# A change to a kernel

A Trainium2 kernel in raw Bass. Each change is traced through the code before it is run; then its result is given, and at the end why.

## The inputs

From the reference program:

~~~python
D_MODEL = 1024
BATCH = 1
SEQ = 512
DEPTH = 2
DEC_BATCH = 8
DEC_SEQ = 8
PAST_LEN = 4096
PAGE_SIZE = 128
N_META = 16
N_MIXERS = 2
SC_WIDTH = 3
CF_WIDTH = 31
D_SC = D_MODEL
D_CF = D_MODEL
N_GROUPS = 4
EXPERTS_PER_GROUP = 8
N_EXPERTS = N_GROUPS * EXPERTS_PER_GROUP
TOP_K = 2
D_EXPERT = D_MODEL // 4
ALPHA = float((2 * DEPTH) ** 0.25)
BETA = float((8 * DEPTH) ** -0.25)
N_A = (DEPTH + 1) // 2
N_B = DEPTH // 2
LN_EPS = 1e-5
kernel_name = "hybrid_shortconv_conformer_hmoe_step"
_drawn_inputs = setup_inputs
def setup_inputs(seed: int = 0) -> dict:
    key = jax.random.key(seed)
    ks = jax.random.split(key, 32)
    f32 = jnp.float32
    nrm = lambda k, shape, s: jax.random.normal(k, shape, f32) * s
    d, F = D_MODEL, D_EXPERT
    return {
        "x_prompt": nrm(ks[0], (BATCH, SEQ, d), 1.0),
        "x_sample": nrm(ks[1], (DEC_BATCH, DEC_SEQ, d), 1.0),
        "state_conv_a": nrm(ks[2], (N_A, DEC_BATCH, SC_WIDTH - 1, D_SC), 1.0),
        "state_conv_b": nrm(ks[3], (N_B, DEC_BATCH, CF_WIDTH - 1, D_CF), 1.0),
        "meta_tokens": nrm(ks[4], (N_META, d), 1.0),
        "sc_w_in": nrm(ks[5], (N_A, d, 3 * D_SC), d ** -0.5),
        "sc_conv_w": nrm(ks[6], (N_A, SC_WIDTH, D_SC), SC_WIDTH ** -0.5),
        "sc_w_out": nrm(ks[7], (N_A, D_SC, d), BETA * D_SC ** -0.5),
        "cf_w_pw1": nrm(ks[8], (N_B, d, 2 * D_CF), d ** -0.5),
        "cf_b_pw1": nrm(ks[9], (N_B, 2 * D_CF), 0.02),
        "cf_conv_w": nrm(ks[10], (N_B, CF_WIDTH, D_CF), CF_WIDTH ** -0.5),
        "cf_conv_b": nrm(ks[11], (N_B, D_CF), 0.02),
        "cf_ln_g": 1.0 + nrm(ks[12], (N_B, D_CF), 0.02),
        "cf_ln_b": nrm(ks[13], (N_B, D_CF), 0.02),
        "cf_w_pw2": nrm(ks[14], (N_B, D_CF, d), BETA * D_CF ** -0.5),
        "cf_b_pw2": nrm(ks[15], (N_B, d), 0.02),
        "ln1_g": 1.0 + nrm(ks[16], (DEPTH, d), 0.02),
        "ln1_b": nrm(ks[17], (DEPTH, d), 0.02),
        "ln2_g": 1.0 + nrm(ks[18], (DEPTH, d), 0.02),
        "ln2_b": nrm(ks[19], (DEPTH, d), 0.02),
        "rt_group_w": nrm(ks[20], (DEPTH, d, N_GROUPS), d ** -0.5),
        "rt_group_b": nrm(ks[21], (DEPTH, N_GROUPS), 0.01),
        "rt_expert_w": nrm(ks[22], (DEPTH, d, N_EXPERTS), d ** -0.5),
        "rt_expert_b": nrm(ks[23], (DEPTH, N_EXPERTS), 0.01),
        "moe_w_gate": nrm(ks[24], (DEPTH, N_EXPERTS, d, F), d ** -0.5),
        "moe_w_up": nrm(ks[25], (DEPTH, N_EXPERTS, d, F), d ** -0.5),
        "moe_w_down": nrm(ks[26], (DEPTH, N_EXPERTS, F, d), BETA * F ** -0.5),
    }
def setup_inputs(seed=0):
    import zlib
    import numpy as np
    out = dict(_drawn_inputs(seed))
    spreads = {}
    factors = {'cf_conv_b': 5.497,
     'cf_ln_g': 17.641,
     'cf_ln_b': 37.373,
     'cf_b_pw2': 16.217,
     'rt_group_b': 114.414,
     'rt_expert_b': 6.693}
    for name, (base, spread) in spreads.items():
        noise = np.random.default_rng([zlib.crc32(name.encode()), seed]).standard_normal(out[name].shape)
        drawn = base * np.exp(spread * noise) if base else spread * noise
        out[name] = __import__('jax').numpy.asarray(drawn.astype(out[name].dtype))
    for name, factor in factors.items():
        out[name] = (out[name] * factor).astype(out[name].dtype)
    return out
~~~

## The kernel

This version passes the check below. Parts that the changes do not touch are left out, as marked.

~~~python
from contextlib import ExitStack
import concourse.bass as bass
from concourse import mybir
ALU = mybir.AluOpType
ACT = mybir.ActivationFunctionType
F32 = mybir.dt.float32
F32R = mybir.dt.float32r
I32 = mybir.dt.int32
U32 = mybir.dt.uint32
BF16 = mybir.dt.bfloat16
AX = mybir.AxisListType.X
P = 128
# ... lines 13 to 15 left out
def build_decoder_step(nc, x_prompt, x_sample, state_a, state_b, meta, sc_w_in, sc_conv_w, sc_w_out,
# ... lines 17 to 19 left out
    _, SEQ, D = x_prompt.shape
    NS, DS, _ = x_sample.shape
    META = meta.shape[0]
    DEPTH, E, _, F = w_gate.shape
    G = rg_w.shape[2]
    EG = E // G
    KA, KB = sc_conv_w.shape[1], cf_conv_w.shape[1]
    HA, HB = KA - 1, KB - 1
    NP = META + SEQ
    T = NP + NS * DS
    NT = -(-T // P)
    ROWS = [min(P, T - t * P) for t in range(NT)]
    C = D // P
    HALF = T // 2
    PH = NP - HALF
    assert NP > HALF and NP - (NT - 1) * P == META and T % 2 == 0 and HALF <= BANK
    WA = HA + NP
    LA = WA + NS * (HA + DS)
# ... lines 38 to 41 left out
    PAIRS = 2 * T
    R = P // 2
    TILES = (PAIRS - E) // R + E
    NDUO = -(-TILES // 2)
    CAP = -(-T // R)
    TAB = 56
    assert TILES + 4 <= TAB <= P and PAIRS > 4 * P and TAB % 2 == 0
    BLANK = 1 << 13
    assert BLANK > 2 * PAIRS
# ... lines 51 to 56 left out
    assert E % SLOTS == 0
    WIN_BLOCKS = 2
    PW_BLOCKS = 3
    DH = D // 2
    with ExitStack() as ctx:
        def sb(name, shape, dt=F32):
            return ctx.enter_context(nc.sbuf_tensor(name, shape, dt))
        def sem(name):
            return ctx.enter_context(nc.semaphore(name))
        ps = ctx.enter_context(nc.psum_tensor("ps", [P, 8, BANK], F32))
        B_TURN, B_RANK, B_LOGIT = 6, 4, 5
        B_GU, B_HIDT, B_Y = 0, 1, 2
# ... lines 69 to 74 left out
        ring = sb("ring", [P, SHARED * SLOT + C * T + DIAGS * P + C * SB])
        assert C * T + DIAGS * P + C * SB >= SLOT
        at = SHARED * SLOT
        mixT = ring[:, at:at + C * T].rearrange("p (c t) -> p c t", c=C)
        at += C * T
# ... lines 80 to 82 left out
        h = sb("h", [P, NT, D])
        KC = C // 2
        WORK = 4640
        ARENA = 2 * C * T + 4 * KC * P + WORK
        base = nc.sbuf_base
        arena = sb("arena", [P, ARENA])
        def rounded(name, shape, at):
            return nc.alloc_sbuf_tensor_at(name, shape, F32R, offset=base + 4 * at)
        hT_hi = rounded("hT_hi", [P, C, T], 0)
        hT_lo = rounded("hT_lo", [P, C, T], C * T)
        w_hi = rounded("w_hi", [P, 2, KC, P], 2 * C * T)
        w_lo = rounded("w_lo", [P, 2, KC, P], 2 * C * T + 2 * KC * P)
        work = arena[:, ARENA - WORK:ARENA]
        stage = sb("stage", [P, D])
        lnp = sb("lnp", [P, 2, D])
# ... lines 98 to 107 left out
        ones = sb("ones", [P, P])
        eps = sb("eps", [P, 1])
# ... lines 110 to 133 left out
        poshf = sb("poshf", [P, 2, 2 * NT])
        idt = sb("idt", [P, NDUO])
        yidx = sb("yidx", [P, NDUO], U32)
        xidx = sb("xidx", [P, NDUO], U32)
        now = sb("now", [P, 2], U32)
        spare = sb("spare", [P, 1])
        bn = sb("bn", [P, NT, 2, 6])
        mv = sb("mv", [P, NT, 2])
        sd = sb("sd", [P, NT, 2])
        u_in = [work[:, i * LA:(i + 1) * LA] for i in range(2)]
        c_sb = [work[:, 2 * LA + i * T:2 * LA + (i + 1) * T] for i in range(2)]
        acc_a = work[:, 2 * LA + 2 * T:2 * LA + 2 * T + LA - HA]
        hT = arena[:, 0:C * T].rearrange("p (c t) -> p c t", c=C)
        NG, WN = T // DS, HB + DS
        NPG = NP // DS
# ... lines 149 to 161 stand in the diff
        diags = [diag[:, i, :] for i in range(DIAGS)] + [arena[:, at + i * P:at + (i + 1) * P] for i in range(more)]
        PE_CONV = 5
        DVE_CONVS = [j for j in range(C) if j != PE_CONV]
        glu_of = {j: glu[i % 2] for i, j in enumerate(DVE_CONVS)} | {PE_CONV: glu[2]}
        window_of = {j: windows[i % 2] for i, j in enumerate(DVE_CONVS)}
        GATE_AT = 22
        GATES_IN = {j: (j + 1,) for j in range(PE_CONV - 1)} | {PE_CONV - 1: (PE_CONV, PE_CONV + 1)}
        GATES_IN |= {j: (j + 1,) for j in range(PE_CONV + 1, C - 1)}
        SUMS_AT = 25
        B_SUM, B_VAR = 2, 0
        SUMMED_EARLY = DVE_CONVS[:PE_CONV]
        assert C == 8
        NHB = NS * HB // 2
        hb_rows = stage[0:NHB]
        xT = work[:, D:2 * D].rearrange("p (k n) -> p k n", n=P)
        FK = F // P
        UNIT = 2 * 2 * F
        assert FK * D == 2 * UNIT and C == 8 and FK == 2
        NCH = C // 2
        at = 0
        w_gu = arena[:, at:at + 2 * NCH * UNIT].rearrange("p (x c n) -> p x c n", x=2, c=NCH)
        at += 2 * NCH * UNIT
        w_dn = arena[:, at:at + 2 * FK * D].rearrange("p (x k n) -> p x k n", x=2, k=FK)
        at += 2 * FK * D
        x_rows, xT_e, y_rows = [arena[:, at + i * D:at + (i + 1) * D] for i in range(3)]
        at += 3 * D
        silu_sb, hid, hidT = [arena[:, at + i * F:at + (i + 1) * F] for i in range(3)]
        assert at + 3 * F <= ARENA
        xT_e = xT_e.rearrange("p (k n) -> p k n", n=P)
        hidT = hidT.rearrange("p (k n) -> p k n", k=FK)
        tail = ring[:, SHARED * SLOT:SHARED * SLOT + 6 * D]
        picked = [tail[:, 2 * D * b:2 * D * (b + 1)] for b in range(3)] + [work[:, 2 * D * b:2 * D * (b + 1)] for b in range(2)]
        at = C * T
        gate_y = [[arena[:, at + (2 * t + c) * P:at + (1 + 2 * t + c) * P] for c in range(2)] for t in range(NT)]
        assert C * T + 2 * NT * P <= 2 * NCH * UNIT
        def z_bank(t):
            return (4, 0, 2)[t % 3]
        assert len(picked) == NT and C * T + DIAGS * P + C * SB >= 6 * D
# ... lines 200 to 206 left out
        assert NT * P + 2 * NT * NDUO <= 1536 and 3584 + 2 * NT * NDUO <= WORK
        LOW_IDS = 5
        assert 2 * T + 2 < 1 << (LOW_IDS + 8)
# ... lines 210 to 213 left out
        harows = work[0:NS * HA, 3 * P:3 * P + D]
        x_dram = nc.dram_tensor("x_rows_dram", (T, D), F32).ap()
        y_dram = nc.dram_tensor("y_rows_dram", (PAIRS, D), F32).ap()
# ... lines 217 to 220 left out
        def cln_g(j): return cvec[:, KA * C + 3 * C + j:KA * C + 3 * C + j + 1]
        def cln_b(j): return cvec[:, KA * C + 4 * C + j:KA * C + 4 * C + j + 1]
        def cf_tap(k, j): return cvec[:, NV + k * C + j:NV + k * C + j + 1]
        h_turn = h[:].rearrange("p t (q k) -> p t k q", k=C)
        def seqs(ap, width):
            return ap.rearrange("p (s w) -> p s w", w=width)
        h_loaded = [sem(f"h_loaded{t}") for t in range(NT)]
        rows_loaded = sem("rows_loaded")
        router_loaded = sem("router_loaded")
        lnp_loaded = sem("lnp_loaded")
        b2_loaded = sem("b2_loaded")
        x_stored = sem("x_stored")
        consts_made = sem("consts_made")
        iota_made = sem("iota_made")
        zeros_made = sem("zeros_made")
        rows_turned = sem("rows_turned")
        rows_act = sem("rows_act")
        w_hi_ready, w_lo_ready, w_used = sem("w_hi_ready"), sem("w_lo_ready"), sem("w_used")
# ... lines 239 to 245 stand in the diff
        h_turned = sem("h_turned")
        hT_act, hT_dve = sem("hT_act"), sem("hT_dve")
        q_done = sem("q_done")
        c_copied, cv_done, a_mixed = sem("c_copied"), sem("cv_done"), sem("a_mixed")
        kept = sem("kept")
        g_done = sem("g_done")
# ... lines 252 to 259 stand in the diff
        h_mul = sem("h_mul")
        var_ready, sd_ready, rstd_ready = sem("var_ready"), sem("sd_ready"), sem("rstd_ready")
        ln_gained, ln_done = sem("ln_gained"), sem("ln_done")
        logits_done, logits_read = sem("logits_done"), sem("logits_read")
        exp_in, exp_out = sem("exp_in"), sem("exp_out")
        cols_ready, cols_turned = sem("cols_ready"), sem("cols_turned")
        picks_ready, ranked, tab_ready = sem("picks_ready"), sem("ranked"), sem("tab_ready")
        places_ready, ids_turned, ids_ready = sem("places_ready"), sem("ids_turned"), sem("ids_ready")
        step_s = sem("dve_step")
        pool_step = sem("pool_step")
        L = range(DEPTH)
        x_loaded = [sem(f"x_loaded{l}") for l in L]
        x_turned = [sem(f"x_turned{l}") for l in L]
        xT_ready = [sem(f"xT_ready{l}") for l in L]
        silu_done = [sem(f"silu_done{l}") for l in L]
# ... lines 275 to 292 left out
        assert [len(v) for v in MIX_PLACES] == MIX_SLOTS
# ... lines 294 to 300 left out
        class Product:
            def __init__(self, index, n, col, pitch, frees):
                self.index, self.n, self.col, self.pitch, self.frees = index, n, col, pitch, frees
# ... lines 304 to 328 left out
        def record(engine, s, first=0, n=2):
# ... lines 330 to 335 left out
        def _(sp):
            given = [0] * SLOTS
            def load_mixer(n, pieces):
                for dst, src in pieces:
                    sp.dma_start(dst, src).then_inc(slot_loaded[place(n)], 16)
                    given[place(n)] += 16
            def mixer_pieces(layer, i):
                n = SEQ_MIX[layer] + i
                s = slot(n)
                if layer == 0 and i < NWIN:
                    w = WIN_BLOCKS * P
                    v = s[:, 0:C * 3 * w].rearrange("p (k g c) -> p k g c", k=C, g=3)
                    src = sc_w_in[0].rearrange("(p k) (g c) -> p k g c", k=C, g=3)
                    return [(v[:, :, to, :], src[:, :, g, i * w:(i + 1) * w]) for to, g in ((0, 1), (1, 2), (2, 0))]
                if layer == 1 and i < NPW:
                    nb = min(PW_BLOCKS, C - i * PW_BLOCKS)
                    v = s[:, 0:C * 2 * nb * P].rearrange("p (k g c) -> p k g c", k=C, g=2)
                    src = cf_w1[0].rearrange("(p k) (g c) -> p k g c", k=C, g=2)
                    c0 = i * PW_BLOCKS * P
                    return [(v[:, :, to, :], src[:, :, g, c0:c0 + nb * P]) for to, g in ((0, 1), (1, 0))]
# ... lines 356 to 359 left out
            def load_expert(layer, r, number=None):
# ... lines 361 to 369 left out
                for dst, src in ((s[:, 0:u], w_gate[layer, e1].rearrange("e (p k) f -> p (e k f)", k=C)),
                                 (s[:, u:2 * u], w_up[layer, e1].rearrange("e (p k) f -> p (e k f)", k=C)),
                                 (s[:, 2 * u:3 * u], w_down[layer, e1].rearrange("e (p k) d -> p (e k d)", k=FK))):
                    sp.dma_start(dst, src, **cond).then_inc(slot_loaded[r % SLOTS], 16)
# ... lines 374 to 377 left out
            def pass_on(n):
                sp.wait_ge(slot_loaded[place(n)], given[place(n)])
                sp.sem_inc(weights_ready, 1)
# ... lines 381 to 389 left out
            for layer in L:
# ... lines 391 to 420 left out
                with sp.Fori(1, E // SLOTS) as g:
                    for r in range(SLOTS):
# ... lines 423 to 425 left out
                        sp.sem_inc(weights_ready, 1)
# ... lines 427 to 444 left out
        def _(act):
# ... lines 446 to 456 left out
            def copy_hT(m):
                t, n = m % NT, ROWS[m % NT]
                act.wait_ge(h_turned, m + 1)
                for i in range(1 if m // NT % 2 else 2):
                    src = ps[:, turn_bank(m) + i, :].rearrange("p (k n) -> p k n", n=P)[:, :, 0:n]
                    if m // NT % 2:
                        last = nc.scalar.copy(xT[:, 0:KC, 0:n], src)
                    elif m >= NT:
                        last = nc.scalar.copy(hT[:, i * KC:(i + 1) * KC, t * P:t * P + n], src)
                    else:
                        last = nc.scalar.copy(hT_hi[:, i * KC:(i + 1) * KC, t * P:t * P + n], src)
                last.then_inc(hT_act, 1)
            def split_hi(p):
                act.wait_ge(weights_ready, p.n + 1)
                for c in range(2):
                    i = 2 * p.index + c
# ... lines 473 to 477 left out
            def deviation(m):
                t, n = m % NT, ROWS[m % NT]
                act.wait_ge(var_ready, m + 1)
                nc.scalar.activation(sd[0:n, t, 0:1], mv[0:n, t, 1:2], ACT.Sqrt, bias=eps[0:n, 0:1]).then_inc(sd_ready, 1)
# ... lines 482 to 489 left out
            def experts(l):
# ... lines 491 to 504 left out
                def body(s, first=False, final=False):
# ... lines 506 to 510 left out
                    nc.scalar.activation(silu_sb, ps[:, B_GU, 0:F], ACT.Silu).then_inc(silu_done[l], 1)
                    if not final:
                        copy_xT(s + 1)
                act.sem_inc(dn_ready[l], 1)
# ... lines 515 to 527 left out
            for p in PRODUCTS[0]:
                split_hi(p)
                if p.index == 1:
# ... lines 531 to 534 left out
                if 4 <= p.index < 4 + NT:
                    scale_h(p.index - 4, h_scaled)
                if p.index % 3 != 1:
                    continue
                j = p.index // 3
# ... lines 540 to 543 left out
                nc.scalar.copy(c_sb[j % 2].rearrange("p (a n) -> p a n", a=2),
                               ps[:, pair:pair + 2, 0:HALF]).then_inc(c_copied, 1)
# ... lines 546 to 548 left out
            for layer in L:
# ... lines 550 to 583 left out
                def read_history(i):
                    act.wait_ge(hist_turned, i + 1)
                    for b in range(2):
                        last = nc.scalar.copy(mixT[:, 4 * b:4 * b + 4, i * NHB:(i + 1) * NHB],
                                              ps[:, 6 + b, 0:4 * NHB].rearrange("p (j n) -> p j n", n=NHB))
                    last.then_inc(hist_read, 1)
                def sigmoid(j):
                    act.wait_ge(g_done, 2 * j + 1)
# ... lines 592 to 594 left out
                    nc.scalar.activation(sig[j % 2].rearrange("p (a n) -> p a n", a=2), ps[:, pair:pair + 2, 0:HALF],
                                         ACT.Sigmoid, bias=bias_g(j)).then_inc(sig_done, 1)
                def history_of(j):
                    return seqs(mixT[:, j, 0:NS * HB], HB)
# ... lines 599 to 602 left out
                def spread_windows(j):
                    i, u, v = DVE_CONVS.index(j), glu_of[j], window_of[j]
                    if i >= 2:
                        act.wait_ge(conv_done, i - 1)
                    nc.scalar.copy(v[:, NPG:NG, 0:HB], history_of(j))
                    act.wait_ge(glu_done, j + 1)
                    for at in range(0, WN, DS):
                        w = min(DS, WN - at)
                        last = nc.scalar.copy(v[:, 0:NPG, at:at + w], seqs(u[:, at:at + NP], DS)[:, :, 0:w])
                    last.then_inc(spread, 1)
                    keep_state(j, v[:, NPG:NG, HB:WN])
                def make_diags(k0, k1):
                    for k in range(k0, k1):
                        if k >= len(diags):
                            act.wait_ge(diag_used, k - len(diags) + 1)
                        nc.scalar.activation(diags[k % len(diags)], ident[:], ACT.Copy,
                                             scale=cf_tap(k, PE_CONV)).then_inc(diag_ready, 1)
                act.wait_ge(h_scaled, NT * 2)
                load_history(0)
                read_history(0)
                load_history(1)
                sigmoid(0)
                read_history(1)
                act.wait_ge(hist_read, 2)
                for j in range(C):
                    if j == PE_CONV:
                        sigmoid(j + 1)
                        nc.scalar.copy(seqs(glu[2][:, WB:LB], WN)[:, :, 0:HB], history_of(j))
                        act.wait_ge(glu_done, j + 1)
                        keep_state(j, seqs(glu[2][:, WB:LB], WN)[:, :, HB:WN])
                        continue
                    spread_windows(j)
                    if j + 1 < C:
                        sigmoid(j + 1)
# ... lines 637 to 660 stand in the diff
            done = [0]
            def step(ins):
                done[0] += 1
                ins.then_inc(pool_step, 1)
                pool.wait_ge(pool_step, done[0])
            step(nc.gpsimd.memset(ident[:], 0.0))
            nc.gpsimd.affine_select(out=ident[:], in_=ident[:], compare_op=ALU.not_equal, fill=1.0, base=0,
                                    pattern=[[-1, P]], channel_multiplier=1).then_inc(consts_made, 1)
            step(nc.gpsimd.memset(before16[:], 1.0))
            nc.gpsimd.affine_select(out=before16[:], in_=before16[:], compare_op=ALU.is_gt, fill=0.0, base=0,
                                    pattern=[[1, P]], channel_multiplier=-1).then_inc(consts_made, 1)
            step(nc.gpsimd.memset(valid[:], 1.0))
            nc.gpsimd.affine_select(out=valid[:], in_=valid[:], compare_op=ALU.is_gt, fill=0.0, base=T,
                                    pattern=[[-P, NT]], channel_multiplier=-1).then_inc(consts_made, 1)
            for dst, base, down in ((iota_m[:], -64, 0), (iota_p[:, 0:1], 0, 1), (iota_p[:, 1:2], 0, R), (iota_n[:], 0, 0),
# ... lines 676 to 696 left out
            for c in range(2):
                nc.gpsimd.tensor_tensor(ids[:, c], ids[:, c], valid[:], ALU.mult).then_inc(iota_made, 1)
            def split_lo(p):
                for c in range(2):
                    i = 2 * p.index + c
                    pool.wait_ge(w_hi_ready, i + 1)
                    nc.gpsimd.tensor_tensor(w_lo[:, i % 2], raw_chunk(p, c), w_hi[:, i % 2].bitcast(F32),
                                            ALU.subtract).then_inc(w_lo_ready, 1)
                if p.frees:
                    pool.wait_ge(w_lo_ready, i + 1)
                    pool.sem_inc(mixer_slots_used, 1)
            def experts(l):
                x_bound, y_bound = pool.to_reg(T - 1), pool.to_reg(PAIRS - 1)
                def at_column(i, column, s, copied):
                    nc.gpsimd.tensor_copy(now[:, i:i + 1], column[:, bass.ds(s, 1)]).then_inc(copied[l], 1)
                    pool.wait_ge(copied[l], s + 1)
                    nc.gpsimd.tensor_tensor(spare[:], blank[:], blank[:], ALU.subtract)
# ... lines 714 to 734 left out
                for t in range(NT):
                    for c in range(2):
                        nc.gpsimd.tensor_scalar(gate_y[t][c], ident[:], gates[:, c, t:t + 1], None,
                                                ALU.mult).then_inc(gates_laid, 1)
                store_y(last)
            pool.wait_ge(consts_made, 1)
            nc.gpsimd.tensor_scalar(keep_h[:], ident[:], ALPHA, None, ALU.mult).then_inc(alpha_laid, 1)
# ... lines 742 to 753 left out
        def _(pe):
# ... lines 755 to 766 left out
            def product_T(p, pair, done):
                for c in range(2):
                    i = 2 * p.index + c
                    pe.wait_ge(w_hi_ready, i + 1)
                    pe.wait_ge(w_lo_ready, i + 1)
                    for kc in range(KC):
                        k = c * KC + kc
                        for w, x in ((w_hi, hT_hi), (w_hi, hT_lo), (w_lo, hT_hi)):
                            for a in range(2):
                                last = nc.tensor.matmul(ps[:, pair + a, 0:HALF], w[:, i % 2, kc, :],
                                                        x[:, k, a * HALF:(a + 1) * HALF],
# ... lines 778 to 782 left out
                pe.wait_ge(done, p.index + 1)
                pe.sem_inc(w_used, 1)
            def product_plain(p, pair, done):
                pe.wait_ge(weights_ready, p.n + 1)
                for k in range(C):
                    w = slot(p.n)[:, 0:C * p.pitch].rearrange("p (k c) -> p k c", k=C)[:, k, p.col:p.col + P]
                    for a in range(2):
                        last = nc.tensor.matmul(ps[:, pair + a, 0:HALF], w, hT[:, k, a * HALF:(a + 1) * HALF],
                                                start=(k == 0), stop=(k == C - 1))
                last.then_inc(done, 1)
                if p.frees:
                    pe.wait_ge(done, p.index + 1)
                    pe.sem_inc(mixer_slots_used, 1)
            def project(layer, t, half):
                n = ROWS[t]
# ... lines 798 to 803 stand in the diff
                last.then_inc(proj_done, 1)
            def route(layer, t):
                n = ROWS[t]
                m = NT * (2 * layer + 1) + t
                pe.wait_ge(hT_act, m + 1)
                pe.wait_ge(hT_dve, turned_by_dve(m + 1))
                w = G + E
                for k in range(C):
                    last = nc.tensor.matmul(ps[0:n, B_LOGIT, t * w:(t + 1) * w], xT[:, k, 0:n],
                                            rw[:, layer, k, :], start=(k == 0), stop=(k == C - 1))
                last.then_inc(logits_done, 1)
            def mixer_tail(layer):
                def turn(t):
                    pe.wait_ge(ln_done, NT * 2 * layer + t + 1)
                    turn_h(NT * (2 * layer + 1) + t)
                for t in range(NT):
# ... lines 820 to 825 left out
                    if t == NT - 1:
                        pe.wait_ge(proj_done, 2 * NT * (layer + 1))
                        pe.sem_inc(mixer_slots_used, 2)
# ... lines 829 to 832 left out
            def alpha_h(layer, t):
                n, bank = ROWS[t], z_bank(t)
                if t >= 3:
                    pe.wait_ge(ln_gained, NT * (2 * layer + 1) + t - 2)
                for half in range(2):
                    nc.tensor.matmul(ps[0:n, bank + half, :], keep_h[0:n, 0:n], h[0:n, t, half * DH:(half + 1) * DH],
                                     start=True, stop=False)
            def combine(layer, t):
                n, bank = ROWS[t], z_bank(t)
                pe.wait_ge(gates_laid, 2 * NT * layer + 2 * t + 2)
                pe.wait_ge(y_fetched[t], 16 * (layer + 1))
                for half in range(2):
                    for c in range(2):
                        at = c * D + half * DH
                        last = nc.tensor.matmul(ps[0:n, bank + half, :], gate_y[t][c][0:n, 0:n], picked[t][0:n, at:at + DH],
# ... lines 848 to 887 left out
            def experts(l):
# ... lines 889 to 897 left out
                def gate_up(s, first):
# ... lines 899 to 901 left out
                    for c in range(NCH):
                        pe.wait_ge(gu_ready[l], NCH * s + (c + 2))
                        for i in range(2):
                            k = 2 * c + i
                            for x in range(2):
                                own = slice(x * R, (x + 1) * R)
                                ins = nc.tensor.matmul(ps[own, B_GU, :], xT_e[:, k, own],
                                                       w_gu[:, x, c, i * 2 * F:(i + 1) * 2 * F],
                                                       start=(k == 0), stop=(k == C - 1))
                        ins.then_inc(gu_used[l], 1)
                def down(s, first):
# ... lines 913 to 915 left out
                    for k in range(FK):
                        pe.wait_ge(dn_ready[l], FK * s + (k + 2))
                        for half in range(2):
                            for x in range(2):
                                own = slice(x * R, (x + 1) * R)
                                ins = nc.tensor.matmul(ps[own, B_Y + half, :], hidT[:, k, own],
                                                       w_dn[:, x, k, half * DH:(half + 1) * DH],
                                                       start=(k == 0), stop=(k == FK - 1))
                        ins.then_inc(dn_used[l], 1)
# ... lines 925 to 931 left out
                pe.sem_inc(dn_used[l], 1)
# ... lines 933 to 959 left out
            for p in PRODUCTS[0]:
                j, r = p.index // 3, p.index % 3
                if p.index == 1:
                    turn_rows()
                if p.index == 3:
                    pe.wait_ge(rows_act, 1)
                if p.index >= 4:
                    pe.wait_ge((a_mixed, c_copied, cv_done)[r], j - 1 if r == 0 else j)
                product_T(p, 2 * (p.index % 4), q_done)
# ... lines 969 to 986 left out
            def conv_taps(k0, k1):
                u = glu_of[PE_CONV]
                if k0 == 0:
                    pe.wait_ge(glu_done, PE_CONV + 1)
                    pe.wait_ge(keep_b, PE_CONV + 1)
                for k in range(k0, k1):
# ... lines 993 to 995 left out
                    nc.tensor.matmul(ps[:, 6, 0:HALF], d, u[:, k:k + HALF], **ends)
                    nc.tensor.matmul(ps[:, 7, 0:PH], d, u[:, k + HALF:k + NP], skip_group_check=True, **ends)
                    last = nc.tensor.matmul(seqs(ps[:, 7, PH:HALF], DS), d,
                                            seqs(u[:, WB:LB], HB + DS)[:, :, k:k + DS],
                                            start=False, stop=(k == KB - 1), skip_group_check=True)
                    last.then_inc(diag_used, 1)
                if k1 == KB:
                    pe.wait_ge(diag_used, KB)
                    pe.sem_inc(pe_conv_done, 1)
            for j in range(C):
                for r in range(2):
                    p = PRODUCTS[1][2 * j + r]
                    if p.index >= 3:
                        pe.wait_ge((glu_done, sig_done)[r], j - 1 if r == 0 else j)
# ... lines 1010 to 1049 stand in the diff
            combine_all(1)
        @block.vector
        def _(dve):
            done = [0]
            def step(ins):
                done[0] += 1
                ins.then_inc(step_s, 1)
                dve.wait_ge(step_s, done[0])
            nc.vector.memset(ones[:], 1.0)
            nc.vector.memset(ones16[:], 1.0)
            nc.vector.memset(eps[:], LN_EPS)
            nc.vector.memset(logit[:], 0.0)
            nc.vector.memset(scan[:], 0.0)
            nc.vector.memset(tab[:], 0)
            nc.vector.memset(stage[:], 0.0).then_inc(zeros_made, 1)
            def copy_hT(m):
                t, n = m % NT, ROWS[m % NT]
                if m // NT % 2:
                    dve.wait_ge(h_turned, m + 1)
                    src = ps[:, B_TURN + 1, :].rearrange("p (k n) -> p k n", n=P)[:, :, 0:n]
                    nc.vector.tensor_copy(xT[:, KC:C, 0:n], src).then_inc(hT_dve, 1)
                    return
                dve.wait_ge(hT_act, m + 1)
                for i in range(2):
                    src = ps[:, turn_bank(m) + i, :].rearrange("p (k n) -> p k n", n=P)[:, :, 0:n]
                    at = (slice(None), slice(i * KC, (i + 1) * KC), slice(t * P, t * P + n))
                    last = nc.vector.tensor_tensor(hT_lo[at], src, hT_hi[at].bitcast(F32), ALU.subtract)
# ... lines 1077 to 1080 left out
            def ln_stats(m, halves):
                t, n = m % NT, ROWS[m % NT]
                for i in range(2):
                    ins = nc.vector.bn_stats(bn[0:n, t, i, :], halves[:, i, :])
                step(ins)
                aggregate(m)
            def ln_apply(m, halves):
# ... lines 1088 to 1092 left out
                nc.vector.scalar_tensor_tensor(out=x, in0=halves, scalar=mv[0:n, t, 0:1], in1=gain,
                                               op0=ALU.subtract, op1=ALU.mult).then_inc(ln_gained, 1)
                dve.wait_ge(sd_ready, m + 1)
                step(nc.vector.reciprocal(sd[0:n, t, 1:2], sd[0:n, t, 0:1]))
                dve.wait_ge(ln_gained, m + 1)
                nc.vector.scalar_tensor_tensor(out=x, in0=x, scalar=sd[0:n, t, 1:2], in1=shift,
                                               op0=ALU.mult, op1=ALU.add).then_inc(ln_done, 1)
# ... lines 1100 to 1105 left out
            def mixer_tail(layer):
                def turned(t):
                    copy_hT(NT * (2 * layer + 1) + t)
                for t in range(NT):
                    m, n = NT * 2 * layer + t, ROWS[t]
                    dve.wait_ge(h_scaled, NT * layer + t + 1)
                    for half in range(2):
# ... lines 1113 to 1117 left out
                        ins = nc.vector.bn_stats(bn[0:n, t, half, :], x)
                        if half == 0 and t >= 1:
                            turned(t - 1)
                    step(ins)
# ... lines 1122 to 1129 left out
            def cut_ids():
# ... lines 1131 to 1136 left out
                step(nc.vector.tensor_tensor(id_parts[:, 1], flat, id_parts[:, 0], ALU.subtract))
            def route(layer):
# ... lines 1139 to 1143 left out
                assert small[8] is dm and small[9] is ex
# ... lines 1145 to 1148 left out
                tt(r_g[:, 0], gl, over(gmax, G), ALU.subtract).then_inc(exp_in, 1)
                step(tt(r_g[:, 1], gl, over(gmax, G), ALU.is_equal))
                step(tt(r_g[:, 1], r_g[:, 1], im_g, ALU.mult))
# ... lines 1152 to 1154 left out
                step(tt(r_pick.rearrange("p t (e g) -> p t e g", g=G), el,
                        r_goh[:].unsqueeze(2).to_broadcast([P, NT, EG, G]), ALU.mult))
                sel, q, oh0, sel2, oh1 = [r_e[:, i] for i in range(5)]
                step(nc.vector.tensor_reduce(sel, r_pick.rearrange("p t (e g) -> p t e g", g=G), AX, ALU.add))
                for src, m, i, oh in ((sel, m1, i1, oh0), (sel2, m2, i2, oh1)):
                    step(nc.vector.tensor_reduce(m, src, AX, ALU.max))
                    step(tt(q, src, over(m, EG), ALU.is_equal))
                    step(tt(q, q, im_e, ALU.mult))
                    step(nc.vector.tensor_reduce(i, q, AX, ALU.min))
                    step(tt(oh, im_e, over(i, EG), ALU.is_equal))
                    if src is sel:
                        step(nc.vector.scalar_tensor_tensor(out=sel2, in0=oh, scalar=-3.0e38, in1=sel,
                                                            op0=ALU.mult, op1=ALU.add))
                tt(dm, m2, m1, ALU.subtract).then_inc(exp_in, 1)
                step(tt(r_goh[:], r_goh[:], over(valid[:], G), ALU.mult))
                for c, oh in ((0, oh0), (1, oh1)):
                    ins = tt(pick[:, c].rearrange("p t (g e) -> p t g e", g=G),
                             r_goh[:].unsqueeze(3).to_broadcast([P, NT, G, EG]),
                             oh.unsqueeze(2).to_broadcast([P, NT, G, EG]), ALU.mult)
                step(ins)
# ... lines 1175 to 1177 left out
                step(nc.vector.reciprocal(gp, gsum))
                step(nc.vector.tensor_scalar(den, ex, 1.0, None, ALU.add))
                step(nc.vector.reciprocal(w1, den))
                step(tt(gates[:, 0, :], gp, w1, ALU.mult))
                step(tt(gates[:, 1, :], gates[:, 0, :], ex, ALU.mult))
# ... lines 1183 to 1191 left out
                src, by = 0, 1
                while by < E:
                    step(tt(scan[:, 1 - src, :, H:], scan[:, src, :, H:], scan[:, src, :, H - by:H + E - by], ALU.add))
                    src, by = 1 - src, 2 * by
                incl = scan[:, src, :, H:]
                step(tt(excl[:], incl, cnt[:, 1:3], ALU.subtract))
                rankp = ps[:, B_RANK, 0:NT * E].rearrange("p (t e) -> p t e", e=E)
                step(nc.vector.scalar_tensor_tensor(out=r_pos[:, 0],
                                                    in0=excl[:, 0, :].unsqueeze(1).to_broadcast([P, NT, E]),
                                                    scalar=float(R), in1=rankp, op0=ALU.mult, op1=ALU.add))
                for c in range(2):
                    step(tt(r_pos[:, 1], r_pos[:, 0], pick[:, c], ALU.mult))
# ... lines 1204 to 1211 left out
                step(tt(r_high[:], r_here.unsqueeze(1).to_broadcast([P, 2, 2 * NT, NDUO]),
                        id_parts[:].unsqueeze(3).to_broadcast([P, 2, 2 * NT, NDUO]), ALU.mult))
# ... lines 1214 to 1216 left out
                one = scan[:, 1 - src, 0, H:]
# ... lines 1218 to 1220 left out
                tt(tsum[:, 0, :], cnt[:, 2, :], one, ALU.mult)
                step(nc.vector.scalar_tensor_tensor(out=tsum[:, 3, :], in0=excl[:, 1, :], scalar=at_p,
                                                    in1=cnt[:, 1, :], op0=ALU.is_le, op1=ALU.mult))
# ... lines 1224 to 1230 left out
                step(nc.vector.tensor_scalar(idt[:], found, 0.5, blank[:, 0:1], ALU.is_lt, ALU.mult))
# ... lines 1232 to 1238 left out
                for i in range(2):
                    nc.vector.tensor_scalar(tab[:, T_LAST + i:T_LAST + i + 1], duos, float(i + 1), None, ALU.subtract)
# ... lines 1241 to 1244 left out
            def experts(l):
# ... lines 1246 to 1259 left out
                def multiply(s, first):
# ... lines 1261 to 1263 left out
                    nc.vector.tensor_tensor(hid, silu_sb, ps[:, B_GU, F:2 * F], ALU.mult).then_inc(hid_done[l], 1)
# ... lines 1265 to 1267 left out
                dve.sem_inc(gu_ready[l], 1)
# ... lines 1269 to 1279 left out
                dve.sem_inc(products_over, 1)
# ... lines 1281 to 1294 left out
            for j in range(C):
# ... lines 1296 to 1300 left out
                nc.vector.tensor_tensor(u[:, HA:HA + HALF], ps[:, pair, 0:HALF], c[:, 0:HALF], ALU.mult)
                nc.vector.tensor_tensor(u[:, HA + HALF:WA], ps[:, pair + 1, 0:PH], c[:, HALF:NP], ALU.mult)
                ins = nc.vector.tensor_tensor(seqs(u[:, WA:LA], HA + DS)[:, :, HA:HA + DS],
                                              seqs(ps[:, pair + 1, PH:HALF], DS), seqs(c[:, NP:T], DS), ALU.mult)
                ins.then_inc(cv_done, 1)
# ... lines 1306 to 1310 left out
                step(nc.vector.tensor_scalar(acc_a, u[:, 0:w], sc_tap(0, j), None, ALU.mult))
                for k in range(1, KA):
                    step(nc.vector.scalar_tensor_tensor(out=acc_a, in0=u[:, k:k + w], scalar=sc_tap(k, j), in1=acc_a,
                                                        op0=ALU.mult, op1=ALU.add))
                dve.wait_ge(q_done, 3 * j + 3)
                pair = 2 * ((3 * j + 2) % 4)
                m = mixT[:, j, :]
                nc.vector.tensor_tensor(m[:, 0:HALF], ps[:, pair, 0:HALF], acc_a[:, 0:HALF], ALU.mult)
                nc.vector.tensor_tensor(m[:, HALF:NP], ps[:, pair + 1, 0:PH], acc_a[:, HALF:NP], ALU.mult)
                sampled = work[:, 2 * LA + 2 * T + WA:2 * LA + 2 * T + LA]
                ins = nc.vector.tensor_tensor(seqs(m[:, NP:T], DS), seqs(ps[:, pair + 1, PH:HALF], DS),
                                              seqs(sampled, HA + DS)[:, :, 0:DS], ALU.mult)
                ins.then_inc(a_mixed, 1)
# ... lines 1324 to 1329 left out
            for u in glu:
                ins = nc.vector.memset(u[:, 0:HB], 0.0)
            ins.then_inc(zeros_made, 1)
            taken = 0
            def gate(j):
                u, sg, pair = glu_of[j], sig[j % 2], 2 * ((2 * j + 1) % 3)
                if j == PE_CONV:
                    new = seqs(u[:, WB:LB], WN)[:, :, HB:WN]
                else:
                    i = DVE_CONVS.index(j)
                    new = window_of[j][:, NPG:NG, HB:WN]
                    if i >= 2:
                        dve.wait_ge(keep_b, DVE_CONVS[i - 2] + 1)
                dve.wait_ge(sig_done, j + 1)
                dve.wait_ge(g_done, 2 * j + 2)
                for out, in0, in1 in (
                        (u[:, HB:HB + HALF], ps[:, pair, 0:HALF], sg[:, 0:HALF]),
                        (u[:, HB + HALF:WB], ps[:, pair + 1, 0:PH], sg[:, HALF:NP]),
                        (new, seqs(ps[:, pair + 1, PH:HALF], DS), seqs(sg[:, NP:T], DS))):
                    ins = nc.vector.scalar_tensor_tensor(out=out, in0=in0, scalar=bias_a(j), in1=in1,
                                                         op0=ALU.add, op1=ALU.mult)
                ins.then_inc(glu_done, 1)
            gate(0)
            for j in DVE_CONVS:
                v = window_of[j]
                sums = (seqs(mixT[:, j, :], DS), seqs(odd_taps, DS))
                dve.wait_ge(spread, DVE_CONVS.index(j) + 1)
                for k in range(KB):
# ... lines 1358 to 1360 left out
                    out, src = sums[k % 2], v[:, :, k:k + DS]
                    if k == 0:
                        ins = nc.vector.tensor_scalar(out, src, cf_tap(k, j), conv_b(j), ALU.mult, ALU.add)
                    elif k == 1:
                        dve.wait_ge(conv_step, taken - 1)
                        ins = nc.vector.tensor_scalar(out, src, cf_tap(k, j), None, ALU.mult)
                    else:
                        dve.wait_ge(conv_step, taken - 1)
                        ins = nc.vector.scalar_tensor_tensor(out=out, in0=src, scalar=cf_tap(k, j), in1=out,
                                                             op0=ALU.mult, op1=ALU.add)
                    ins.then_inc(conv_step, 1)
                    taken += 1
                dve.wait_ge(conv_step, taken)
                nc.vector.tensor_tensor(mixT[:, j, :], mixT[:, j, :], odd_taps, ALU.add).then_inc(conv_step, 1)
                taken += 1
                dve.wait_ge(conv_step, taken)
# ... lines 1377 to 1393 stand in the diff
            combine(1)
_INS = ['x_prompt', 'x_sample', 'state_conv_a', 'state_conv_b', 'meta_tokens', 'sc_w_in', 'sc_conv_w', 'sc_w_out',
        'cf_w_pw1', 'cf_b_pw1', 'cf_conv_w', 'cf_conv_b', 'cf_ln_g', 'cf_ln_b', 'cf_w_pw2', 'cf_b_pw2',
        'ln1_g', 'ln1_b', 'ln2_g', 'ln2_b', 'rt_group_w', 'rt_group_b', 'rt_expert_w', 'rt_expert_b',
        'moe_w_gate', 'moe_w_up', 'moe_w_down']
def kernel(**inputs):
    import numpy as _np
    import concourse.bacc as _bacc
    from concourse import mybir as _mybir
    from concourse.bass_utils import run_bass_kernel_spmd as _run
    nc = _bacc.Bacc("TRN2", target_bir_lowering=False, num_devices=1)
    arrays, args = {}, []
    for name in _INS:
        a = _np.ascontiguousarray(inputs[name])
# ... lines 1408 to 1412 left out
    for i, shape in enumerate(outs):
# ... lines 1414 to 1417 left out
~~~

## The check

Each version is built for the chip and then run in the instruction-level simulator with its race detector on. The run must end, and the outputs must be finite and agree with the reference within bounds. A version can fail by a data race, a semaphore race, a deadlock, NaN or inf, wrong values, a read of memory that it has not written, or a refusal by the build. The simulator fills memory that was never written with NaN and refuses most reads of bytes that still belong to an earlier tile.

## Change 1, to the kernel above

~~~diff
--- before.py
+++ after.py
@@ -149,13 +149,13 @@
         assert NP % DS == 0 and HALF % DS == 0 and NG - NPG == NS
         at = C * T
         windows = [arena[:, at + i * NG * WN:at + (i + 1) * NG * WN].rearrange("p (g w) -> p g w", w=WN) for i in range(2)]
-        squares = [arena[:, at + i * T:at + (i + 1) * T] for i in range(4)]
-        assert 4 * T <= 2 * NG * WN
+        squares = [arena[:, j * T:(j + 1) * T] for j in range(C)]
         at += 2 * NG * WN
         glu = [arena[:, at + i * LB:at + (i + 1) * LB] for i in range(3)]
         at += 3 * LB
         sig = [arena[:, at + i * T:at + (i + 1) * T] for i in range(2)]
         mean_sb, rstd_sb = sig
+        halves_of = [slice(0, HALF), slice(HALF, T)]
         odd_taps = arena[:, at + 2 * T:at + 3 * T]
         at += 3 * T
         more = (ARENA - at) // P
@@ -239,7 +239,6 @@
         diag_ready, diag_used = sem("diag_ready"), sem("diag_used")
         pe_conv_done, pe_conv_read = sem("pe_conv_done"), sem("pe_conv_read")
         hist_loaded, hist_turned, hist_read = sem("hist_loaded"), sem("hist_turned"), sem("hist_read")
-        squares_used = sem("squares_used")
         slot_loaded = [sem(f"slot_loaded{i}") for i in range(SLOTS)]
         weights_ready = sem("weights_ready")
         mixer_slots_used = sem("mixer_slots_used")
@@ -252,8 +251,9 @@
         sig_done, glu_done, spread = sem("sig_done"), sem("glu_done"), sem("spread")
         keep_b = sem("keep_b")
         conv_step, conv_done = sem("conv_step"), sem("conv_done")
-        sums_done, mean_ready, centred, squared = sem("sums_done"), sem("mean_ready"), sem("centred"), sem("squared")
-        vars_done, csd_ready, normed, b_mixed = sem("vars_done"), sem("csd_ready"), sem("normed"), sem("b_mixed")
+        sums_done, centred, squared, mean_squared = sem("sums_done"), sem("centred"), sem("squared"), sem("mean_squared")
+        vars_done, var_kept, csd_ready = sem("vars_done"), sem("var_kept"), sem("csd_ready")
+        normed, b_mixed = sem("normed"), sem("b_mixed")
         state_turned, state_act, state_out = sem("state_turned"), sem("state_act"), sem("state_out")
         proj_done, z_done = sem("proj_done"), sem("z_done")
         h_scaled = sem("h_scaled")
@@ -637,24 +637,34 @@
                     if j == PE_CONV + 1:
                         make_diags(0, len(diags))
                 make_diags(len(diags), KB)
+                def square(j):
+                    nc.scalar.activation(squares[j], mixT[:, j, :], ACT.Square).then_inc(squared, 1)
+                act.wait_ge(g_done, 2 * C)
+                for i, j in enumerate(DVE_CONVS[:PE_CONV]):
+                    act.wait_ge(conv_done, i + 1)
+                    square(j)
                 act.wait_ge(pe_conv_done, 1)
                 nc.scalar.activation(mixT[:, PE_CONV, :].rearrange("p (a n) -> p a n", a=2), ps[:, 6:8, 0:HALF],
                                      ACT.Identity, bias=conv_b(PE_CONV)).then_inc(pe_conv_read, 1)
+                act.wait_ge(pe_conv_read, 1)
+                square(PE_CONV)
+                for i in range(PE_CONV, C - 1):
+                    act.wait_ge(conv_done, i + 1)
+                    square(DVE_CONVS[i])
+                for a, own in enumerate(halves_of):
+                    act.wait_ge(centred, a + 1)
+                    nc.scalar.activation(odd_taps[:, own], mean_sb[:, own], ACT.Square).then_inc(mean_squared, 1)
+                for a, own in enumerate(halves_of):
+                    act.wait_ge(var_kept, a + 1)
+                    nc.scalar.activation(rstd_sb[:, own], rstd_sb[:, own], ACT.Sqrt, bias=eps[:, 0:1]).then_inc(csd_ready, 1)
                 state_rows(1, SB)
                 act.dma_start(new_b_prompt[0, 0], stage[0:HB, :]).then_inc(state_out, 16)
                 act.dma_start(new_b_sample[0, :, HB - DS:HB, :], stage[HB:SB, :]).then_inc(state_out, 16)
-                for j in range(C):
-                    act.wait_ge(centred, j + 1)
-                    if j >= 4:
-                        act.wait_ge(squares_used, j - 3)
-                    nc.scalar.activation(squares[j % 4], mixT[:, j, :], ACT.Square).then_inc(squared, 1)
-                act.wait_ge(vars_done, 1)
-                nc.scalar.activation(rstd_sb.rearrange("p (a n) -> p a n", a=2), ps[:, B_VAR:B_VAR + 2, 0:HALF], ACT.Sqrt,
-                                     bias=eps[:, 0:1], scale=1.0 / D).then_inc(csd_ready, 1)
-                for j in range(C):
-                    act.wait_ge(normed, j + 1)
-                    nc.scalar.activation(mixT[:, j, :], mixT[:, j, :], ACT.Silu, bias=cln_b(j),
-                                         scale=cln_g(j)).then_inc(b_mixed, 1)
+                for a, own in enumerate(halves_of):
+                    for j in range(C):
+                        act.wait_ge(normed, C * a + j + 1)
+                        nc.scalar.activation(mixT[:, j, own], mixT[:, j, own], ACT.Silu, bias=cln_b(j),
+                                             scale=cln_g(j)).then_inc(b_mixed, 1)
             act.wait_ge(state_out, 16 * 5)
         @block.gpsimd
         def _(pool):
@@ -798,6 +808,8 @@
                 n0 = SEQ_MIX[layer] + MIX_SLOTS[layer] - 2
                 w = slot(n0 + half)[:, 0:C * DH].rearrange("p (j n) -> p j n", j=C)
                 pe.wait_ge(weights_ready, n0 + half + 1)
+                if layer == 1:
+                    pe.wait_ge(b_mixed, C if t * P + n <= HALF else 2 * C)
                 for j in range(C):
                     last = nc.tensor.matmul(ps[0:n, 2 * (t % 2) + half, :], mixT[:, j, t * P:t * P + n],
                                             w[:, j, :], start=(j == 0), stop=(j == C - 1))
@@ -1010,40 +1022,34 @@
                     product_plain(p, 2 * (p.index % 3), g_done)
                     if j == 0:
                         turn_history(r)
-            order = SUMMED_EARLY + [j for j in DVE_CONVS[:-1] if j not in SUMMED_EARLY] + [PE_CONV, DVE_CONVS[-1]]
-            def sum_block(j):
+            order = SUMMED_EARLY + [PE_CONV] + DVE_CONVS[PE_CONV:]
+            def sum_block(j, bank, src):
+                for a, own in enumerate(halves_of):
+                    last = nc.tensor.matmul(ps[:, bank + a, 0:HALF], ones[:], src[:, own],
+                                            start=(j == order[0]), stop=(j == order[-1]))
+                return last
+            def sum_both(j):
                 if j == PE_CONV:
                     pe.wait_ge(pe_conv_read, 1)
                 else:
                     pe.wait_ge(conv_done, DVE_CONVS.index(j) + 1)
-                for a in range(2):
-                    last = nc.tensor.matmul(ps[:, B_SUM + a, 0:HALF], ones[:], mixT[:, j, a * HALF:(a + 1) * HALF],
-                                            start=(j == order[0]), stop=(j == order[-1]))
-                return last
+                sums = sum_block(j, B_SUM, mixT[:, j, :])
+                pe.wait_ge(squared, order.index(j) + 1)
+                return sums, sum_block(j, B_VAR, squares[j])
             conv_taps(0, SUMS_AT)
             pe.wait_ge(glu_done, C)
             for j in SUMMED_EARLY:
-                sum_block(j)
+                sum_both(j)
             conv_taps(SUMS_AT, KB)
             for j in order[len(SUMMED_EARLY):]:
-                last = sum_block(j)
-            last.then_inc(sums_done, 1)
+                sums, squared_sums = sum_both(j)
+            sums.then_inc(sums_done, 1)
+            squared_sums.then_inc(vars_done, 1)
             pe.wait_ge(keep_b, C)
             pe.wait_ge(sig_done, C)
             for j in range(C):
                 last = nc.tensor.transpose(ps[0:SB, 4 + j // 4, (j % 4) * P:(j % 4 + 1) * P], keep[:, j, 0:SB], ident[:])
             last.then_inc(state_turned, 1)
-            for j in range(C):
-                if j == 0:
-                    pe.wait_ge(mean_ready, 1)
-                pe.wait_ge(squared, j + 1)
-                for a in range(2):
-                    last = nc.tensor.matmul(ps[:, B_VAR + a, 0:HALF], ones[:], squares[j % 4][:, a * HALF:(a + 1) * HALF],
-                                            start=(j == 0), stop=(j == C - 1))
-                last.then_inc(squares_used, 1)
-            pe.wait_ge(squares_used, C)
-            pe.sem_inc(vars_done, 1)
-            pe.wait_ge(b_mixed, C)
             mixer_tail(1)
             rank(1)
             experts(1)
@@ -1377,17 +1383,24 @@
                 dve.sem_inc(conv_done, 1)
             dve.wait_ge(pe_conv_read, 1)
             dve.wait_ge(sums_done, 1)
-            ins = nc.vector.tensor_scalar(mean_sb.rearrange("p (a n) -> p a n", a=2), ps[:, B_SUM:B_SUM + 2, 0:HALF], 1.0 / D, None,
-                                          ALU.mult)
-            ins.then_inc(mean_ready, 1)
-            dve.wait_ge(mean_ready, 1)
-            for j in range(C):
-                nc.vector.tensor_tensor(mixT[:, j, :], mixT[:, j, :], mean_sb, ALU.subtract).then_inc(centred, 1)
-            dve.wait_ge(csd_ready, 1)
-            step(nc.vector.reciprocal(mean_sb, rstd_sb))
-            dve.wait_ge(squared, C)
-            for j in range(C):
-                nc.vector.tensor_tensor(mixT[:, j, :], mixT[:, j, :], mean_sb, ALU.mult).then_inc(normed, 1)
+            for a, own in enumerate(halves_of):
+                nc.vector.tensor_scalar(mean_sb[:, own], ps[:, B_SUM + a, 0:HALF], 1.0 / D, None, ALU.mult).then_inc(centred, 1)
+            dve.wait_ge(vars_done, 1)
+            for a, own in enumerate(halves_of):
+                dve.wait_ge(mean_squared, a + 1)
+                nc.vector.scalar_tensor_tensor(out=rstd_sb[:, own], in0=ps[:, B_VAR + a, 0:HALF], scalar=1.0 / D,
+                                               in1=odd_taps[:, own], op0=ALU.mult, op1=ALU.subtract).then_inc(centred, 1)
+            for a, own in enumerate(halves_of):
+                dve.wait_ge(centred, a + 3)
+                nc.vector.tensor_scalar(rstd_sb[:, own], rstd_sb[:, own], 0.0, None, ALU.max).then_inc(var_kept, 1)
+            for a, own in enumerate(halves_of):
+                for j in range(C):
+                    nc.vector.tensor_tensor(mixT[:, j, own], mixT[:, j, own], mean_sb[:, own], ALU.subtract).then_inc(centred, 1)
+                dve.wait_ge(csd_ready, a + 1)
+                step(nc.vector.reciprocal(rstd_sb[:, own], rstd_sb[:, own]))
+                for j in range(C):
+                    dve.wait_ge(centred, 4 + C * a + j + 1)
+                    nc.vector.tensor_tensor(mixT[:, j, own], mixT[:, j, own], rstd_sb[:, own], ALU.mult).then_inc(normed, 1)
             mixer_tail(1)
             route(1)
             experts(1)
~~~

### Trace

1. Hunks in order.
 - Buffers: `squares` becomes eight blocks `arena[:, j*T:(j+1)*T]`; `halves_of` is added; `at` is unchanged.
 - Semaphores: `squares_used` and `mean_ready` go; `mean_squared` and `var_kept` come; the net count is unchanged.
 - ACT: squares of raw conv outputs, squares of the mean into `odd_taps`, Sqrt in place per half, and Silu per half.
 - `project`: a `b_mixed` wait for layer 1.
 - PE: sums into banks 2, 3 (`B_SUM`) and 0, 1 (`B_VAR`) are interleaved; the second square pass and the `b_mixed` wait before `mixer_tail(1)` go.
 - DVE: variance as E[x²] − mean², centring and scaling by halves.

2. Sizes. NP = 16 + 512 = 528, T = 592, HALF = 296, PH = 232, NT = 5, C = 8. `squares` covers words 0 to 4736, which is exactly `hT`. `windows` starts at C*T = 4736, so DVE's conv inputs are disjoint from it.
 Could ACT overwrite `hT` while PE reads it? `product_plain` is layer 1's reader, and its final matmul increments `g_done`. There are 16 products, and ACT issues `act.wait_ge(g_done, 2 * C)` before the first `square`. All reads are over. ACT writes all 592 columns of block j before PE reads it, so nothing unwritten is read.

3. Order of `squared`. DVE_CONVS = [0,1,2,3,4,6,7]. ACT squares 0..4 after `conv_done` 1..5, then 5 after `pe_conv_read`, then 6 and 7 after `conv_done` 6 and 7. PE's `order` = [0..4] + [5] + [6,7], and it waits for `squared` at `order.index(j) + 1`: 1 for j=0, 6 for j=5, 8 for j=7. Each count names the right block. Start is set only at j=0 and stop only at j=7, in four separate banks, so no group's clear reaches another group.

4. Does PE now wait on ACT while ACT waits on PE? Before the early sums PE runs taps 0..24. ACT must first finish `make_diags(len(diags), KB)`, whose last trip k=30 waits for `diag_used` at 31 − len(diags). LB = 558 + 8·38 = 862. The end of `odd_taps` is 4736 + 5624 + 2586 + 1776 = 14722, ARENA = 9472 + 2048 + 4640 = 16160, so `more` = 1438 // 128 = 11. With at least 11 diagonals the wait is at most 20, and 25 taps have been issued. That cycle does not form.
 ACT then squares 0..4 before waiting for `pe_conv_done`; PE needs only those five before taps 25..30. Square 5 follows `pe_conv_read`. ACT's last `spread_windows(7)` needs `conv_done` 5 and `glu_done` 8; by `GATES_IN`, gate 7 belongs to the conv of j=6, and no printed wait there rests on PE's sums.

5. Banks 0 and 1 are written earlier than before. Who might still read them? Product 15 sits at pair 2·(15 % 3) = 0, read by `gate(7)`. PE waits `glu_done` at C before any early sum, and `gate(7)` is the eighth increment. `sigmoid(7)` reads product 14 in banks 4, 5, and `gate(7)` waited for it. Conv taps use 6, 7. At the end DVE reads banks 2, 3 after `sums_done`, while PE may still write 0, 1 for j=7: different banks. `sums_done` is attached to the a=1 sum matmul; matmuls complete in program order, so a=0 is also finished.

6. Mean and variance. DVE's `centred` goes to 1, 2 for the means, and ACT waits a+1 before squaring `mean_sb[:, own]`. Is `odd_taps` still in use by the conv? DVE waits `conv_step` at `taken` after its last add, before issuing the means, so ACT's write follows every read.
 DVE waits `vars_done` and `mean_squared` a+1, then writes `rstd_sb` and raises `centred` to 3, 4. `rstd_sb` is `sig[1]`, whose last reader `gate(7)` finished before `glu_done` 8. The `scalar_tensor_tensor` has one PSUM input and one SBUF input, which is legal: the Trainium skill on PSUM allows one tensor input from there. The clamp waits `centred` a+3, so its in-place read is not stale. The same waits cover the later read of `mean_sb`; the skill on the Vector engine says its queue is in order but that a dependent read needs a semaphore, and one exists.

7. Sqrt waits `var_kept` a+1 and uses eps with no scale, right because the variance is already divided by D. DVE waits `csd_ready` a+1 before the reciprocal, and `step` waits for it.
 Centring starts only after `vars_done`, which follows PE's wait for `squared` 8 and its own sum reads, so nobody still reads raw `mixT`. The multiply waits `centred` at 4 + 8a + j + 1: 5 for the first, 12 for the last of half 0, 20 for the end. These match 4 + 16 increments, all from one in-order engine. Silu waits `normed` 8a + j + 1: 1 to 16.

8. Values. The variance formula cancels, but the sums are fp32 over 1024 channels. The bias spread is about 0.11 beside an ordinary conv spread, so the mean is not large against the deviation. The clamp removes a negative result; Sqrt gets at least eps. The channel affine stays in Silu.

9. Removed waits. `pe.wait_ge(b_mixed, C)` now stands in `project`: t=0 ends at 128 and t=1 at 256, both ≤ 296, so 8 is enough; t=2 ends at 384 and waits 16, as do later tiles. Half 1 of `mixT` is disjoint from columns 0..255.
 `project` for t=0 writes banks 0, 1 and for t=1 banks 2, 3. Could DVE still be reading sums? `b_mixed` 8 follows `normed` 8, which DVE issues after both means and both variances, proven complete by `centred` 3 and 4. The removed `mean_ready` and `squares_used` protected reuse of four blocks; now there are eight and no reuse.

10. ACT runs `state_rows` after the Sqrts. PE's state transposes follow its sums, and neither needs `b_mixed`, so no cycle opens there. The unprinted expert code reuses the arena; its guard cannot be read, but the routing tables follow the projection, which follows `b_mixed` and hence `vars_done`.

11. Weighing. The riskiest new access is the squares over `hT`, closed by `act.wait_ge(g_done, 2 * C)`; next is the ACT–PE loop over diagonals, closed by at least 11 slots. No fault was found, so the forecast is that the version builds, ends and agrees.

Verdict before the run: it passes the check (chance of passing: 88 in 100).

### Result

The version passed the check. It also gave the right result on a Trainium2 chip.

## Why change 1 passed

A near version failed with a data race:

~~~text
PsumBankConflict: PSUM bank conflict (core 0): Activation READ(ps) and the earlier DVE READ(ps) both use PSUM bank 2, partitions 0-31, and nothing orders them: the earlier instruction is DVE instruction #709 and engine Activation is only synchronized with DVE instructions through #708.
[cut]
~~~

From that version to this one:

~~~diff
--- before.py
+++ after.py
@@ -652,7 +652,7 @@
                     act.wait_ge(conv_done, i + 1)
                     square(DVE_CONVS[i])
-                act.wait_ge(sums_done, 1)
-                nc.scalar.activation(odd_taps.rearrange("p (a n) -> p a n", a=2), ps[:, B_SUM:B_SUM + 2, 0:HALF], ACT.Square,
-                                     scale=1.0 / D).then_inc(mean_squared, 1)
+                for a, own in enumerate(halves_of):
+                    act.wait_ge(centred, a + 1)
+                    nc.scalar.activation(odd_taps[:, own], mean_sb[:, own], ACT.Square).then_inc(mean_squared, 1)
                 for a, own in enumerate(halves_of):
                     act.wait_ge(var_kept, a + 1)
@@ -1386,7 +1386,7 @@
             for a, own in enumerate(halves_of):
                 nc.vector.tensor_scalar(mean_sb[:, own], ps[:, B_SUM + a, 0:HALF], 1.0 / D, None, ALU.mult).then_inc(centred, 1)
-            dve.wait_ge(mean_squared, 1)
             dve.wait_ge(vars_done, 1)
             for a, own in enumerate(halves_of):
+                dve.wait_ge(mean_squared, a + 1)
                 nc.vector.scalar_tensor_tensor(out=rstd_sb[:, own], in0=ps[:, B_VAR + a, 0:HALF], scalar=1.0 / D,
                                                in1=odd_taps[:, own], op0=ALU.mult, op1=ALU.subtract).then_inc(centred, 1)
~~~

The easiest place to break is the sum in PSUM banks 2 and 3 (`B_SUM`). DVE reads it to form `mean_sb`, and ACT needs the mean, to square it, at about the same time. In this version ACT never reads the sum from those banks: `act.wait_ge(centred, a + 1)` is followed by `nc.scalar.activation(odd_taps[:, own], mean_sb[:, own], ACT.Square)`, an SBUF read ordered after the DVE instruction that wrote the half.

The near version had ACT wait only for `sums_done` and then read `ps[:, B_SUM:B_SUM + 2, 0:HALF]`. DVE, also released by `sums_done`, reads `ps[:, B_SUM + a, 0:HALF]`. Nothing ordered the two, and the message says so: Activation READ and DVE READ both use bank 2, partitions 0-31; DVE instruction #709 is likely the first mean read.

The deciding rule is in the message and in the Trainium skill's page on PSUM: two engines on one bank and quadrant at once collide, reads against reads included. The other new bank reads are ordered too: DVE reads `B_VAR` only after `vars_done`, and PE reuses banks 0 to 3 only after `b_mixed`, which follows them.

The trace in hindsight. The forecast was right. Steps 5 and 6 decided it: step 5 orders PE's writes against DVE's reads of banks 2 and 3, and step 6 has ACT square `mean_sb`, not PSUM. No step names the ACT against DVE read conflict that the near version met, and step 11 ranks `hT` riskiest instead.

Recounted: LB = 862, `more` = 11, a `diag_used` wait of at most 20 against 25 taps, and `centred` ending at 20. One sentence is false: step 9 says that `mean_ready` and `squares_used` both protected reuse of the four square blocks. Only `squares_used` did; `mean_ready` told DVE that the mean was written before it centred, and held PE's first square sum, and the first duty now rests on `centred`. The verdict does not depend on it.

Step 10 left the unprinted expert code open, and step 4 rests partly on the unprinted `DIAGS` and LB lines; the run settles these for the simulator, and the chip gave the right result. Step 8's judgement on cancellation is settled for these inputs.

To carry over. When a change lets a second engine use a PSUM sum, check that its access to that bank is ordered against the first engine's, even if both only read; taking the value from the SBUF copy behind that copy's semaphore removes the conflict.
